# A change to a kernel

A Trainium2 kernel in raw Bass. Each change is traced through the code before it is run; then its result is given, and at the end why.

## The inputs

From the reference program:

~~~python
D_MODEL = 2048
BATCH = 1
SEQ = 256
DEPTH = 1
ATTN_HEAD_DIM = 128
ATTN_HEADS = D_MODEL // ATTN_HEAD_DIM
ATTN_WIDTH = ATTN_HEADS * ATTN_HEAD_DIM
MOBA_BLOCK = 256
MOBA_TOPK = 3
QUERY_CHUNK = 32
SSM_EXPAND = 2
SSM_INNER = SSM_EXPAND * D_MODEL
SSM_HEAD_DIM = 64
SSM_HEADS = SSM_INNER // SSM_HEAD_DIM
SSM_GROUPS = 8
SSM_STATE = 128
SSM_CONV = 4
SSM_CHUNK = 128
SSM_CONV_DIM = SSM_INNER + 2 * SSM_GROUPS * SSM_STATE
N_BRANCHES = 2
D_FF = 4 * D_MODEL
IN_SPLITS = (ATTN_WIDTH, ATTN_WIDTH, ATTN_WIDTH, SSM_INNER, SSM_CONV_DIM, SSM_HEADS, N_BRANCHES * D_MODEL)
IN_COLS = 3 * ATTN_WIDTH + SSM_INNER + SSM_CONV_DIM + SSM_HEADS + N_BRANCHES * D_MODEL
EPS = 1e-6
NEG_INF = -1e30
kernel_name = "hybrid_moba_ssd_gated_block"
_drawn_inputs = setup_inputs
def setup_inputs(seed: int = 0) -> dict:
    key = jax.random.key(seed)
    ks = jax.random.split(key, 18)
    f32 = jnp.float32
    def normal(k, shape, scale):
        return jax.random.normal(k, shape, f32) * scale
    x = normal(ks[0], (BATCH, SEQ, D_MODEL), 1.0)
    mix_norm_w = 1.0 + normal(ks[1], (DEPTH, D_MODEL), 0.02)
    w_in = normal(ks[2], (DEPTH, D_MODEL, IN_COLS), D_MODEL ** -0.5)
    q_norm_w = 1.0 + normal(ks[3], (DEPTH, ATTN_HEAD_DIM), 0.02)
    k_norm_w = 1.0 + normal(ks[4], (DEPTH, ATTN_HEAD_DIM), 0.02)
    conv_w = normal(ks[5], (DEPTH, SSM_CONV, SSM_CONV_DIM), SSM_CONV ** -0.5)
    conv_b = normal(ks[6], (DEPTH, SSM_CONV_DIM), 0.01)
    dt0 = jnp.exp(jax.random.uniform(ks[7], (DEPTH, SSM_HEADS), f32, math.log(1e-3), math.log(1e-1)))
    dt_bias = dt0 + jnp.log(-jnp.expm1(-dt0))
    a_log = jnp.log(jax.random.uniform(ks[8], (DEPTH, SSM_HEADS), f32, 1.0, 16.0))
    d_skip = 1.0 + normal(ks[9], (DEPTH, SSM_HEADS), 0.02)
    ssm_norm_w = 1.0 + normal(ks[10], (DEPTH, SSM_INNER), 0.02)
    w_attn_out = normal(ks[11], (DEPTH, ATTN_WIDTH, D_MODEL), ATTN_WIDTH ** -0.5)
    w_ssm_out = normal(ks[12], (DEPTH, SSM_INNER, D_MODEL), SSM_INNER ** -0.5)
    w_out = normal(ks[13], (DEPTH, D_MODEL, D_MODEL), D_MODEL ** -0.5)
    mlp_norm_w = 1.0 + normal(ks[14], (DEPTH, D_MODEL), 0.02)
    w_up = normal(ks[15], (DEPTH, D_MODEL, D_FF), D_MODEL ** -0.5)
    w_down = normal(ks[16], (DEPTH, D_FF, D_MODEL), D_FF ** -0.5)
    return {"x": x, "mix_norm_w": mix_norm_w, "w_in": w_in, "q_norm_w": q_norm_w, "k_norm_w": k_norm_w,
            "conv_w": conv_w, "conv_b": conv_b, "dt_bias": dt_bias, "a_log": a_log, "d_skip": d_skip,
            "ssm_norm_w": ssm_norm_w, "w_attn_out": w_attn_out, "w_ssm_out": w_ssm_out, "w_out": w_out,
            "mlp_norm_w": mlp_norm_w, "w_up": w_up, "w_down": w_down}
def setup_inputs(seed=0):
    import zlib
    import numpy as np
    out = dict(_drawn_inputs(seed))
    spreads = {}
    factors = {'mix_norm_w': 3.267,
     'q_norm_w': 8.0,
     'k_norm_w': 8.0,
     'conv_b': 7.886,
     'd_skip': 200.0,
     'ssm_norm_w': 16.128,
     'mlp_norm_w': 10.126}
    for name, (base, spread) in spreads.items():
        noise = np.random.default_rng([zlib.crc32(name.encode()), seed]).standard_normal(out[name].shape)
        drawn = base * np.exp(spread * noise) if base else spread * noise
        out[name] = __import__('jax').numpy.asarray(drawn.astype(out[name].dtype))
    for name, factor in factors.items():
        out[name] = (out[name] * factor).astype(out[name].dtype)
    return out
~~~

## The kernel

This version passes the check below. Parts that the changes do not touch are left out, as marked.

~~~python
import concourse.bass as bass
from concourse import mybir
from contextlib import ExitStack
D = 2048
T = 256
P = 128
NTOK = T // P
HD = 128
NH = D // HD
INNER = 2 * D
SHD = 64
SNH = INNER // SHD
# ... lines 13 to 22 left out
COLS = 512
KT = D // P
UK = 2
US = KT // UK
# ... lines 27 to 32 left out
B_GATE = 40
B_SSM = 44
B_OUT = 52
B_MLP = 56
def build(nc, x, mix_norm_w, w_in, q_norm_w, k_norm_w, conv_w, conv_b, dt_bias, a_log, d_skip, ssm_norm_w,
          w_attn_out, w_ssm_out, w_out, mlp_norm_w, w_up, w_down, out):
# ... lines 39 to 44 stand in the diff
    x, w_in, w_attn_out, w_ssm_out = x[0], w_in[0], w_attn_out[0], w_ssm_out[0]
    w_out, w_up, w_down, out = w_out[0], w_up[0], w_down[0], out[0]
    ctx = ExitStack()
    with ctx:
        BASE = 16512
        KB = 1024
        at = {"RAW": 0, "HI": 16 * KB, "LO": 32 * KB, "A": 48 * KB, "B": 80 * KB, "C": 112 * KB, "D": 144 * KB,
              "E": 164 * KB, "W": 180 * KB}
        def sb(name, region, off, shape, dt=f32):
            return nc.alloc_sbuf_tensor_at(name, shape, dt, offset=BASE + at[region] + off)
# ... lines 55 to 64 left out
        hT_hi = sb("hT_hi", "B", 0, [P, KT, T], f32r)
        hT_lo = sb("hT_lo", "B", 16 * KB, [P, KT, T], f32r)
# ... lines 67 to 78 left out
        fT_hi = sb("fT_hi", "C", 0, [P, KT, T], f32r)
        fT_lo = sb("fT_lo", "C", 16 * KB, [P, KT, T], f32r)
# ... lines 81 to 92 left out
        arow = sb("arow", "W", 8 * KB, [P, HG, P])
        M = sb("M", "W", 0, [P, HG, P])
        zs = sb("zs", "W", 4 * KB, [P, NTOK, COLS])
        xf = sb("xf", "W", 12 * KB, [P, HG, SHD])
        xd = sb("xd", "W", 14 * KB, [P, HG, SHD])
        yoff = sb("yoff", "W", 16 * KB, [P, HG, SHD])
        BTg = sb("BTg", "W", 18 * KB, [P, T])
        CTg = sb("CTg", "W", 19 * KB, [P, T])
        cb01 = sb("cb01", "W", 20 * KB, [P, P])
        cbm = sb("cbm", "W", 20 * KB + 512, [P, P])
        dtT = sb("dtT", "W", 0, [P, T])
        la = sb("la", "W", 1 * KB, [P, NTOK, SNH])
        y_st = [sb(f"y_st{i}", "W", 4 * KB * i, [P, NTOK, GW]) for i in range(2)]
        blank = sb("blank", "W", 4 * KB, [P, P])
# ... lines 107 to 112 stand in the diff
            for s in shape[1:]:
                n *= s
            t = sb(name, "W", woff[0], shape, dt)
            woff[0] += -(-n // 32) * 32
            return t
        ident = small("ident", [P, P])
        tri = small("tri", [P, P])
        strict = small("strict", [P, P])
        tri_mid = sb("tri_mid", "W", 13 * KB, [P, P])
# ... lines 122 to 138 left out
        acumT = sb("acumT", "W", 12 * KB, [P, T])
# ... lines 140 to 150 left out
        assert BASE + at["W"] + woff[0] <= 229344, (woff[0], 229344 - BASE - at["W"])
# ... lines 152 to 156 left out
        ps = [ctx.enter_context(nc.psum_tensor(f"ps{i}", [P, 512], f32)) for i in range(8)]
        SETS = [(ps[0], ps[1]), (ps[2], ps[3]), (ps[4], ps[5])]
        def sem(name):
            return ctx.enter_context(nc.semaphore(name))
# ... lines 161 to 255 left out
        x_again = sem("x_again")
        h_sq = sem("h_sq")
        h_T = sem("h_T")
        hT_hi_done = sem("hT_hi_done")
        hT_lo_done = sem("hT_lo_done")
        hsum_done = sem("hsum_done")
# ... lines 262 to 268 stand in the diff
        last_tile0 = sem("last_tile0")
        last_tile1 = sem("last_tile1")
# ... lines 271 to 276 stand in the diff
            shape[axis] = n
            return a.to_broadcast(shape)
        def heads(ap, n):
            return ap.rearrange("p (h d) -> p h d", h=n)
        def later(n):
            return not (isinstance(n, int) and n == 0)
        block = ctx.enter_context(nc.Block())
        @block.sync
        def _(sp):
            def load_block(b, w, row0, col0):
                for s in range(SLOTS if isinstance(b, int) and b == 0 else 0, US):
# ... lines 288 to 309 left out
            with sp.Fori(1, 4) as g:
# ... lines 311 to 313 left out
            with sp.Fori(0, 4) as m:
                load_block(B_CONV + m, w_in, 0, XBC0 + INNER + m * COLS)
            with sp.Fori(0, 8) as m:
                load_block(B_CONV + 4 + m, w_in, 0, XBC0 + m * COLS)
            def load_rows(n, g, c):
                if later(n):
# ... lines 320 to 335 left out
            with sp.Fori(2, 5) as j1:
                ssd_loads(j1)
            with sp.Fori(0, 4) as j:
                load_block(B_GATE + j, w_in, 0, GATE0 + D + j * COLS)
            with sp.Fori(0, 4) as j:
                load_block(B_SSM + 2 * j, w_ssm_out, 0, j * COLS)
                load_block(B_SSM + 2 * j + 1, w_ssm_out, D, j * COLS)
            with sp.Fori(0, 4) as j:
                load_block(B_OUT + j, w_out, 0, j * COLS)
            with sp.Fori(0, 4) as q:
                with sp.Fori(0, 4) as u:
                    load_block(B_MLP + 8 * q + u, w_up, 0, q * D + u * COLS)
                with sp.Fori(0, 4) as d:
# ... lines 349 to 359 left out
        def _(pe):
            mm = nc.tensor.matmul
            def transpose(dst, src):
                return nc.tensor.transpose(dst, src, ident[:, :])
            def first_unit(hi, lo):
                for kk in range(UK):
# ... lines 366 to 371 left out
                    for t in range(NTOK):
                        last = mm(SETS[0][t][:, :], hi[:, kk, t * P:(t + 1) * P], wlo[0][:, kk, :], start=False,
                                  stop=False)
                last.then_inc(unit_used, 1)
            def stream(b, k, uses, hi, lo, kt0=0, ready=None, after=None, first=None, from_unit=0):
                if later(uses):
                    pe.wait_ge(set_free[k], uses)
                for s in range(from_unit, US):
                    if ready:
                        ready(s)
# ... lines 382 to 384 left out
                    for t in range(NTOK):
                        for kk in range(UK):
# ... lines 387 to 392 left out
                            last = mm(dst, xl, whi[sl][:, kk, :], start=False, stop=(s == US - 1 and kk == UK - 1))
                        if first and t == 0 and s == US - 1:
                            last.then_inc(first, 1)
                    last.then_inc(unit_used, 1)
                    for f in (after or {}).get(s, ()):
# ... lines 398 to 406 left out
            def x_transposes(i):
                def f():
# ... lines 409 to 411 left out
                    for kk in range(2):
                        for t in range(NTOK):
                            kt = 2 * i + kk
                            last = transpose(ps[x_bank(i, kk)][:, kk * T + t * P:kk * T + (t + 1) * P],
                                             x_in[:, t, kt * P:(kt + 1) * P])
                    last.then_inc(x_T, 1)
# ... lines 418 to 422 left out
                def f():
                    pe.wait_ge(normed, 2 * n + 2)
                    if later(n):
                        pe.wait_ge(probT_ready, n)
                    transpose(ps[7][:, P:2 * P], prob[:, 0:P])
                    transpose(ps[7][:, 2 * P:3 * P], prob[:, P:2 * P])
                    transpose(ps[7][:, 0:P], prob[:, 2 * P:3 * P]).then_inc(p_T, 1)
# ... lines 430 to 452 left out
                def f():
                    if later(n):
                        pe.wait_ge(aT_lo_done, n)
                    mm(ps[6][:, 0:T], qT[:, hh, P:T], kT[:, hh, :], start=True, stop=True)
                    mm(ps[6][:, T:T + P], qT[:, hh, 0:P], kT[:, hh, 0:P], start=True, stop=True).then_inc(scores, 1)
                return f
            def qk_transposes(g):
                def f():
                    for i, (st, (ba, bb)) in enumerate(((q_st, SETS[0]), (k_st, SETS[1]))):
                        pe.wait_ge(qk_normed, 2 * g + i + 1)
                        pe.wait_ge(set_free[i], g + 1)
                        for hh in range(4):
                            for t in range(NTOK):
                                o = (hh % 2) * T + t * P
                                last = transpose((ba, bb)[hh // 2][:, o:o + P], st[:, t, hh * HD:(hh + 1) * HD])
                        last.then_inc(qk_T, 1)
                return f
            def par_transposes():
# ... lines 471 to 474 left out
                for i in range(2):
                    last = nc.tensor.transpose(ps[4][:, 128 * (i + 1):128 * (i + 1) + 96], prow[0:96, 1 + i, :],
                                               ident[0:96, 0:96])
                last.then_inc(par_T, 1)
            def dt_matmuls():
# ... lines 480 to 484 left out
                for kt in range(1, KT):
                    last = mm(ps[6][:, 0:T], dtw_hl[:, kt, :], xT_hi[:, kt, :], start=False, stop=(kt == KT - 1))
                last.then_inc(dt_mm, 1)
            def dt_transposes():
                pe.wait_ge(dtT_ready, 1)
                for t in range(NTOK):
                    last = transpose(ps[7][:, t * P:(t + 1) * P], dtT[:, t * P:(t + 1) * P])
                last.then_inc(dt_back, 1)
            def decay_matmuls():
# ... lines 494 to 499 left out
                for c in range(NTOK):
                    last = mm(ps[6][0:SNH, T + c * P:T + (c + 1) * P], la[:, c, :], tri_mid[:, :], start=True,
                              stop=True)
                last.then_inc(dec_mm, 1)
# ... lines 504 to 508 left out
            stream(B_QKV, 0, 0, xT_hi, xT_lo, ready=lambda s: pe.wait_ge(xT_lo_done, 2 * s + 2), after=a, from_unit=1)
# ... lines 510 to 524 left out
            def conv_T(m, i, staged, backs):
                def f():
# ... lines 527 to 533 left out
                    for c in range(4):
                        for t in range(NTOK):
                            o = (c % 2) * T + t * P
                            last = transpose(ps[4 + c // 2][:, o:o + P], c_st[i][:, t, c * P:(c + 1) * P])
                    last.then_inc(c_T, 1)
                return f
            def conv_back(m, src):
                def f():
                    pe.wait_ge(c_silu, m + 1)
                    for t in range(NTOK):
                        for c in range(4):
                            last = transpose(ps[4 + t][:, c * P:(c + 1) * P], src[:, c, t * P:(t + 1) * P])
                    last.then_inc(c_back, 1)
# ... lines 547 to 555 left out
            stream(B_CONV, 0, 4, xT_hi, xT_lo, after=a[0])
            pe.wait_ge(qkT_ready, 8)
            stream(B_CONV + 1, 1, 4, xT_hi, xT_lo, after=conv_after(0, 0, 5, 0, more=a[1]))
            stream(B_CONV + 2, 0, 5, xT_hi, xT_lo, after=conv_after(1, 1, 5, 0, more=a[2]))
            stream(B_CONV + 3, 1, 5, xT_hi, xT_lo, after=conv_after(2, 0, 6, 0))
            stream(B_CONV + 4, 0, 6, xT_hi, xT_lo, after=conv_after(3, 1, 6, 0))
            with pe.Fori(0, 3) as i:
                stream(B_CONV + 5 + 2 * i, 1, 6 + i, xT_hi, xT_lo, after=conv_after(4 + 2 * i, 0, 7 + i, 2 * i, cT))
                stream(B_CONV + 6 + 2 * i, 0, 7 + i, xT_hi, xT_lo, after=conv_after(5 + 2 * i, 1, 7 + i, 1 + 2 * i, cT))
            stream(B_CONV + 11, 1, 9, xT_hi, xT_lo, after=conv_after(10, 0, 10, 6, cT))
            def ssd_off(n, g):
                def f():
                    pe.wait_ge(xf_ready, n)
                    pe.wait_ge(cb01_ready, g + 1)
                    if later(g):
                        pe.wait_ge(yo_done, g)
                    mm(ps[7][:, :], cb01[:, :], xd[:, :, :].rearrange("p h d -> p (h d)"), start=True,
                       stop=True).then_inc(off_mm, 1)
                return f
            def ssd_y(n, c, g):
                def f():
# ... lines 577 to 580 left out
                    for hh in range(HG):
                        last = mm(ps[6][:, hh * SHD:(hh + 1) * SHD], M[:, hh, :], xf[:, hh, :], start=True,
                                  stop=True)
                    last.then_inc(y_mm, 1)
                return f
            def ssd_after(n, c, g):
                def seg():
                    pe.wait_ge(g_copied, g + 1)
                    if later(n):
# ... lines 590 to 592 left out
                if later(n):
# ... lines 594 to 599 left out
            def ssd_blocks(j):
                b = B_SSD + 4 * j
                stream(b, 0, 10 + 2 * j, xT_hi, xT_lo, after=ssd_after(4 * j, 0, 2 * j))
                stream(b + 1, 1, 10 + 2 * j, xT_hi, xT_lo, after=ssd_after(4 * j + 1, 1, 2 * j))
                stream(b + 2, 0, 11 + 2 * j, xT_hi, xT_lo, after=ssd_after(4 * j + 2, 0, 2 * j + 1))
                stream(b + 3, 1, 11 + 2 * j, aT_hi, aT_lo, after=ssd_after(4 * j + 3, 1, 2 * j + 1))
            ssd_blocks(0)
            with pe.Fori(1, 4) as j:
                ssd_blocks(j)
            def y_transposes(G, i):
                def f():
                    pe.wait_ge(y_copied, G + 1)
                    for c in range(4):
                        for t in range(NTOK):
                            o = (c % 2) * T + t * P
                            last = transpose(ps[4 + 2 * i + c // 2][:, o:o + P], y_st[i][:, t, c * P:(c + 1) * P])
                    last.then_inc(y_T, 1)
                return f
            with pe.Fori(0, 2) as i:
                for k in range(2):
                    jb = 2 * i + k
                    G = 2 * jb
                    stream(B_GATE + jb, k, 18 + i, xT_hi, xT_lo,
                           after={2: [y_transposes(G, 0)], 6: [y_transposes(G + 1, 1)]})
            def m_transposes(j):
                def f():
                    pe.wait_ge(m_ready, j + 1)
                    if later(j):
                        pe.wait_ge(gT_lo_done, 2 * j)
                    for c in range(4):
                        for t in range(NTOK):
                            o = (c % 2) * T + t * P
                            last = transpose(ps[4 + c // 2][:, o:o + P], m_st[:, t, c * P:(c + 1) * P])
                    last.then_inc(m_T, 1)
                return f
            stream(B_SSM, 0, 20, sT_hi, sT_lo, ready=lambda s: pe.wait_ge(sT_lo_done, 2 * s + 2))
            stream(B_SSM + 1, 1, 20, sT_hi, sT_lo, kt0=KT, ready=lambda s: pe.wait_ge(sT_lo_done, KT + 2 * s + 2))
            def ssm_out(j):
                stream(B_SSM + 2 * j, 0, 20 + j, sT_hi, sT_lo, after={3: [m_transposes(j - 1)]})
                stream(B_SSM + 2 * j + 1, 1, 20 + j, sT_hi, sT_lo, kt0=KT)
            ssm_out(1)
            with pe.Fori(2, 4) as j:
                ssm_out(j)
            def h_transposes(j):
                def f():
                    pe.wait_ge(set_free[j % 2], 25 + j // 2)
                    ba = 6 if j % 2 == 0 else 4
# ... lines 647 to 650 left out
                    for c in range(4):
                        for t in range(NTOK):
                            o = (c % 2) * T + t * P
                            last = transpose(ps[ba + c // 2][:, o:o + P],
                                             h[:, t, j * COLS + c * P:j * COLS + (c + 1) * P])
                    last.then_inc(h_T, 1)
                return f
            def merged_ready(s):
                if s == 0:
                    pe.wait_ge(gT_lo_done, 6)
                if s == 6:
                    pe.wait_ge(gT_lo_done, 8)
# ... lines 663 to 681 stand in the diff
                if s == 6:
                    pe.wait_ge(hT_lo_done, KT)
            def mlp(q):
# ... lines 685 to 700 stand in the diff
            with pe.Fori(1, 4) as q:
                mlp(q)
        @block.scalar
        def _(act):
            A = nc.scalar.activation
            def split(b, s):
# ... lines 707 to 709 left out
                if not (isinstance(b, int) and b == 0 and s < SLOTS):
                    act.wait_ge(unit_used, US * b + s - SLOTS + 1)
                A(whi[s % SLOTS][:, :, :], raw[s % SLOTS][:, :, :], ACT.Copy).then_inc(hi_ready, 1)
            def steps(b, work=None, last=False, early=None):
                for s in range(US):
                    for f in (early or {}).get(s, ()):
                        f()
                    if not (last and s + LEAD >= US):
# ... lines 718 to 728 left out
            A(gss[:, :], ident[:, 0:2], ACT.Copy)
            act.wait_ge(mix_T, 1)
            A(par[:, 0:KT], ps[0][:, 0:KT], ACT.Copy).then_inc(mix_ready, 1)
            act.wait_ge(mix_ready, 1)
            def x_hi(i):
                def f(kks=(0, 1)):
                    act.wait_ge(x_T, i + 1)
                    for kk in kks:
                        kt = 2 * i + kk
                        A(xT_hi[:, kt, :], ps[x_bank(i, kk)][:, kk * T:(kk + 1) * T], ACT.Copy,
                          scale=par[:, MIX_C + kt:MIX_C + kt + 1]).then_inc(xT_hi_done, 1)
# ... lines 740 to 742 left out
            A(whi[0][:, 0, :], raw[0][:, 0, :], ACT.Copy).then_inc(half_hi, 1)
            x_hi(0)((1,))
            act.wait_ge(raw_in[0], 16)
            A(whi[0][:, 1, :], raw[0][:, 1, :], ACT.Copy).then_inc(hi_ready, 1)
# ... lines 747 to 752 left out
            def dtw_round():
                act.wait_ge(dtw_loaded, 16)
                A(dtw_hl[:, :, 0:SNH], dtw[:, :, :], ACT.Copy).then_inc(dtw_hi_done, 1)
            def par_copy():
                act.wait_ge(par_T, 1)
                A(par[:, MLP_C:CW_C], ps[4][:, 0:CW_C - MLP_C], ACT.Copy)
                A(par[:, CW_C:CW_C + 96], ps[4][:, 128:224], ACT.Copy)
                A(par[:, CW_C + 96:NPAR], ps[4][:, 256:352], ACT.Copy).then_inc(par_ready, 1)
            def evac_qk(g, i, st):
                def f():
                    block_done(B_QKV + 3 * g + i)
                    if isinstance(g, int) and g == 0:
# ... lines 765 to 767 left out
                    A(st[:, 0, :], SETS[i][0][:, :], ACT.Copy, scale=rstd1[:, 0:1])
                    A(st[:, 1, :], SETS[i][1][:, :], ACT.Copy, scale=rstd1[:, 1:2]).then_inc(set_free[i], 1)
                return f
            def evac_v(g):
                def f():
                    block_done(B_QKV + 3 * g + 2)
                    if later(g):
                        act.wait_ge(pv, 4 * g)
                    A(v_st[:, 0, :], SETS[2][0][:, :], ACT.Copy, scale=rstd1[:, 0:1])
                    A(v_st[:, 1, :], SETS[2][1][:, :], ACT.Copy, scale=rstd1[:, 1:2]).then_inc(set_free[2], 1)
                return f
            def evac_qkT(g):
                def f():
                    for i, (dst, w) in enumerate(((qT, QN_C), (kT, KN_C))):
                        act.wait_ge(qk_T, 2 * g + i + 1)
                        act.wait_ge(const_ready, 2)
                        if later(g):
                            act.wait_ge(scores, 4 * g)
                        A(dst[:, 0:2, :], heads(SETS[i][0][:, :], 2), ACT.Copy, scale=par[:, w:w + 1])
                        A(dst[:, 2:4, :], heads(SETS[i][1][:, :], 2), ACT.Copy, scale=par[:, w:w + 1]) \
                            .then_inc(qkT_ready, 1)
                return f
            def at_exp(n):
                def f():
                    act.wait_ge(maxed, 2 * n + 2)
                    if later(n):
                        act.wait_ge(normed, 2 * n)
                    A(prob[:, 0:T], prob[:, 0:T], ACT.Exp, bias=negmax[:, 0:1], accum_out=psum_[:, 0:1])
                    A(prob[:, T:T + P], prob[:, T:T + P], ACT.Exp, bias=negmax[:, 1:2],
                      accum_out=psum_[:, 1:2]).then_inc(expd, 1)
                return f
            def at_copy(n):
                def f():
                    act.wait_ge(p_T, n + 1)
                    if later(n):
                        act.wait_ge(pv, n)
                    A(probT[:, :], ps[7][:, 0:3 * P], ACT.Copy).then_inc(probT_ready, 1)
                return f
            def at_hi(n):
                def f():
                    act.wait_ge(pv, n + 1)
                    A(aT_hi[:, bass.ds(n, 1), :].rearrange("p a t -> p (a t)"), ps[6][:, 0:T], ACT.Copy) \
                        .then_inc(aT_hi_done, 1)
# ... lines 811 to 820 left out
            def dt_chain():
                act.wait_ge(dt_back, 1)
                act.wait_ge(rstd1_ready, 1)
                for t in range(NTOK):
                    A(dts[0][:, t, :], ps[7][:, t * P:t * P + SNH], ACT.Copy, scale=rstd1[:, t:t + 1])
                    i = A(dts[6][:, t, :], ps[7][:, t * P + SNH:(t + 1) * P], ACT.Copy, scale=rstd1[:, t:t + 1])
# ... lines 827 to 833 left out
            def dtT_copy():
                act.wait_ge(dt_mm, 1)
                A(dtT[:, :], ps[6][:, 0:T], ACT.Copy).then_inc(dtT_ready, 1)
# ... lines 837 to 858 left out
            def conv_evac(m, k, i):
                def f():
                    block_done(B_CONV + m)
                    if not (isinstance(m, int) and m < 2):
                        act.wait_ge(c_T, m - 1)
                    A(c_st[i][:, 0, :], SETS[k][0][:, :], ACT.Copy, scale=rstd1[:, 0:1])
                    A(c_st[i][:, 1, :], SETS[k][1][:, :], ACT.Copy, scale=rstd1[:, 1:2]).then_inc(set_free[k], 1)
# ... lines 866 to 879 left out
                def f():
                    act.wait_ge(c_tap, 12 * m + 12)
                    A(dst, cacc[:, :, :], ACT.Silu).then_inc(c_silu, 1)
                return f
            def conv_out(m):
                def f():
                    g = m - 4
                    act.wait_ge(c_back, g + 1)
                    A(xs[:, bass.ds(g, 1), 0, :].rearrange("p a n -> p (a n)"), ps[4][:, :], ACT.Copy)
                    A(xs[:, bass.ds(g, 1), 1, :].rearrange("p a n -> p (a n)"), ps[5][:, :], ACT.Copy) \
                        .then_inc(c_out, 1)
# ... lines 891 to 906 left out
            with act.Fori(0, 3) as i:
# ... lines 908 to 911 left out
                def f():
                    act.wait_ge(seg_done, n + 1)
                    A(M[:, :, :], M[:, :, :], ACT.Exp).then_inc(dec_done, 1)
                return f
            def z_sigmoid(b, g):
                def f():
                    block_done(b)
                    if later(g):
                        act.wait_ge(yz_done, g)
                        act.wait_ge(ysq_done, 2 * g)
                    for t in range(NTOK):
                        A(zs[:, t, :], SETS[0][t][:, :], ACT.Sigmoid, scale=rstd1[:, t:t + 1]).then_inc(z_sig, 1)
                return f
            def agate(b, j):
                def f():
                    block_done(b)
                    for t in range(NTOK):
                        i = A(merged[:, t, bass.ds(j * COLS, COLS)], SETS[1][t][:, :], ACT.Sigmoid,
                              scale=rstd1[:, t:t + 1])
                    i.then_inc(set_free[1], 1)
                return f
            def y_squares(g):
                def f():
                    act.wait_ge(yz_done, g + 1)
                    if later(g):
                        act.wait_ge(yrs_done, g)
                    for t in range(NTOK):
                        A(zs[:, t, :], xs[:, bass.ds(g, 1), t, :].rearrange("p a n -> p (a n)"), ACT.Square,
                          accum_out=gss[:, t:t + 1]).then_inc(ysq_done, 1)
                return f
            def ssd_blocks(j):
# ... lines 943 to 945 left out
                if later(j):
# ... lines 947 to 954 left out
            with act.Fori(1, 4) as j:
                ssd_blocks(j)
            def sgate_evac(b, k, j):
                def f():
                    block_done(b)
                    for t in range(NTOK):
                        i = A(sgate[:, t, bass.ds(j * COLS, COLS)], SETS[k][t][:, :], ACT.Sigmoid,
                              scale=rstd1[:, t:t + 1])
                    i.then_inc(set_free[k], 1)
                return f
            def s_hi(G, i):
                def f():
                    act.wait_ge(y_T, G + 1)
                    for c in range(4):
                        A(sT_hi[:, bass.ds(4 * G + c, 1), :].rearrange("p a t -> p (a t)"),
                          ps[4 + 2 * i + c // 2][:, (c % 2) * T:(c % 2 + 1) * T], ACT.Copy,
                          scale=sw[i][:, c:c + 1]).then_inc(sT_hi_done, 1)
                return f
            with act.Fori(0, 2) as i:
# ... lines 974 to 977 left out
            def half_evac(j):
                def f():
                    block_done(B_SSM + 2 * j)
                    if later(j):
                        act.wait_ge(m_step, 3 * j)
                    for t in range(NTOK):
                        i = A(s_half[:, t, :], SETS[0][t][:, :], ACT.Copy)
                    i.then_inc(set_free[0], 1)
                return f
            def g_hi(j):
                def f():
                    act.wait_ge(m_T, j + 1)
                    for i in range(2):
                        A(gT_hi[:, bass.ds(4 * j + 2 * i, 2), :], heads(ps[4 + i][:, :], 2), ACT.Copy) \
                            .then_inc(gT_hi_done, 1)
# ... lines 993 to 995 left out
            with act.Fori(1, 4) as j:
# ... lines 997 to 1002 left out
                def f():
                    act.wait_ge(set_free[j % 2], 25 + j // 2)
                    act.wait_ge(h_sq, 2 * j)
                    for t in range(NTOK):
                        A(zs[:, t, :], h[:, t, j * COLS:(j + 1) * COLS], ACT.Square,
                          accum_out=hss[:, t, j:j + 1]).then_inc(h_sq, 1)
                return f
            def h_hi(j):
                def f():
                    act.wait_ge(h_T, j + 1)
                    ba = 6 if j % 2 == 0 else 4
                    for c in range(4):
                        kt = 4 * j + c
                        A(hT_hi[:, kt, :], ps[ba + c // 2][:, (c % 2) * T:(c % 2 + 1) * T], ACT.Copy,
                          scale=par[:, MLP_C + kt:MLP_C + kt + 1]).then_inc(hT_hi_done, 1)
                return f
            steps(B_OUT, {2: [g_hi(3), reload_x]})
            for j in range(1, 4):
                steps(B_OUT + j, {1: [h_squares(j - 1)], 2: [h_hi(j - 1)]})
            def relu(b, k, n):
# ... lines 1023 to 1041 stand in the diff
                for u in range(4):
                    w = {7: [relu(b + u, u % 2, 4 * q + u)]}
# ... lines 1044 to 1058 stand in the diff
        def _(dve):
            V = nc.vector
            def split(b, s):
                if s >= US:
                    b, s = b + 1, s - US
                dve.wait_ge(hi_ready, US * b + s + 1)
                V.tensor_tensor(wlo[s % SLOTS][:, :, :], raw[s % SLOTS][:, :, :], fp(whi[s % SLOTS][:, :, :]),
                                ALU.subtract).then_inc(lo_ready, 1)
            def steps(b, work=None, last=False, early=None):
                for s in range(US):
                    for f in (early or {}).get(s, ()):
                        f()
                    if not (last and s + LEAD >= US):
# ... lines 1072 to 1078 left out
            def x_lo(i):
                def f(kks=(0, 1)):
                    for kk in kks:
                        kt = 2 * i + kk
                        dve.wait_ge(xT_hi_done, 2 * i + 2 if i else kk + 1)
                        V.scalar_tensor_tensor(xT_lo[:, kt, :], ps[x_bank(i, kk)][:, kk * T:(kk + 1) * T],
                                               par[:, MIX_C + kt:MIX_C + kt + 1], fp(xT_hi[:, kt, :]), ALU.mult,
                                               ALU.subtract).then_inc(xT_lo_done, 1)
# ... lines 1087 to 1089 left out
            V.tensor_tensor(wlo[0][:, 0, :], raw[0][:, 0, :], fp(whi[0][:, 0, :]), ALU.subtract).then_inc(half_lo, 1)
            x_lo(0)((1,))
            dve.wait_ge(hi_ready, 1)
            V.tensor_tensor(wlo[0][:, 1, :], raw[0][:, 1, :], fp(whi[0][:, 1, :]), ALU.subtract).then_inc(lo_ready, 1)
# ... lines 1094 to 1096 left out
            def dtw_rest():
                dve.wait_ge(dtw_hi_done, 1)
                V.tensor_tensor(dtw_hl[:, :, SNH:2 * SNH], dtw[:, :, :], fp(dtw_hl[:, :, 0:SNH]), ALU.subtract) \
# ... lines 1100 to 1143 left out
            def qk_sums(g, i):
                def f():
                    n = 2 * g + i
                    dve.wait_ge(qk_sq, n + 1)
                    if later(n):
# ... lines 1149 to 1154 left out
                def f():
                    n = 2 * g + i
                    dve.wait_ge(qk_rstd, n + 1)
                    v = st[:, :, :].rearrange("p t (h d) -> p (t h) d", d=HD)
                    V.tensor_tensor(v, v, over(rqk[:, :], 2, HD), ALU.mult).then_inc(qk_normed, 1)
                return f
            def at_bias(n, hh):
                def f():
                    dve.wait_ge(scores, n + 1)
                    if hh == 0:
                        dve.wait_ge(slope_done, (n // 4 if isinstance(n, int) else slope_group[0]) + 1)
                    if later(n):
# ... lines 1167 to 1179 left out
                def f():
                    dve.wait_ge(expd, n + 1)
                    V.reciprocal(pinv[:, :], psum_[:, :]).then_inc(inv_done, 1)
                    dve.wait_ge(inv_done, n + 1)
                    V.tensor_scalar(prob[:, 0:T], prob[:, 0:T], pinv[:, 0:1], None, ALU.mult).then_inc(normed, 1)
                    V.tensor_scalar(prob[:, T:T + P], prob[:, T:T + P], pinv[:, 1:2], None, ALU.mult) \
                        .then_inc(normed, 1)
                return f
            def at_lo(n):
                def f():
                    dve.wait_ge(aT_hi_done, n + 1)
                    V.tensor_tensor(aT_lo[:, bass.ds(n, 1), :].rearrange("p a t -> p (a t)"), ps[6][:, 0:T],
                                    fp(aT_hi[:, bass.ds(n, 1), :].rearrange("p a t -> p (a t)")),
                                    ALU.subtract).then_inc(aT_lo_done, 1)
# ... lines 1194 to 1255 left out
            def ssd_seg(n, c, g):
                def f():
# ... lines 1258 to 1260 left out
                    V.tensor_tensor(M[:, :, :], arow[:, :, :], over(acum[:, c, bass.ds(g * HG, HG)], 2, P),
                                    ALU.subtract).then_inc(seg_raw, 1)
# ... lines 1263 to 1266 left out
                def f():
                    dve.wait_ge(cb_mm, n + 1)
                    V.tensor_tensor(cbm[:, :], ps[6][:, 0:P], tri[:, :], ALU.mult).then_inc(cbm_done, 1)
                    if c == 0:
                        if later(g):
                            dve.wait_ge(off_mm, g)
                        V.tensor_copy(cb01[:, :], ps[6][:, P:T]).then_inc(cb01_ready, 1)
                return f
            def ssd_M(n):
                def f():
                    dve.wait_ge(cbm_done, n + 1)
                    dve.wait_ge(dec_done, n + 1)
                    V.tensor_tensor(M[:, :, :], M[:, :, :], over(cbm[:, :], 1, HG), ALU.mult) \
                        .then_inc(M_ready, 1)
                return f
            def ssd_y(n, c, g):
                def f():
# ... lines 1284 to 1286 left out
                    if c == 1:
                        dve.wait_ge(off_mm, g + 1)
                        V.tensor_tensor(yoff[:, :, :], heads(ps[7][:, :], HG),
# ... lines 1290 to 1296 left out
                def f():
                    for t in range(NTOK):
                        dve.wait_ge(z_sig, 2 * g + 2)
                        i = V.scalar_tensor_tensor(zs[:, t, :], SETS[0][t][:, :], rstd1[:, t:t + 1], zs[:, t, :],
                                                   ALU.mult, ALU.mult)
                    i.then_inc(set_free[0], 1)
                return f
            def y_gated(g, k):
                def f():
                    dve.wait_ge(y_done, g + 1)
                    dve.wait_ge(set_free[0], 11 + g)
                    v = xs[:, bass.ds(g, 1), :, :].rearrange("p a t n -> p (a t) n")
                    V.tensor_tensor(v, v, zs[:, :, :], ALU.mult).then_inc(yz_done, 1)
                return f
            def y_norm(g):
                def f():
                    dve.wait_ge(ysq_done, 2 * g + 2)
                    if later(g):
# ... lines 1315 to 1322 left out
                def f():
                    block_done(b)
                    dve.wait_ge(set_free[1], 11 + 2 * j)
                    for t in range(NTOK):
                        v = merged[:, t, bass.ds(j * COLS, COLS)]
                        i = V.tensor_tensor(v, v, SETS[1][t][:, :], ALU.mult)
                    i.then_inc(set_free[1], 1)
                return f
            def ssd_blocks(j):
# ... lines 1332 to 1334 left out
                if later(j):
# ... lines 1336 to 1347 left out
            with dve.Fori(1, 4) as j:
                ssd_blocks(j)
            def s_lo(G, i):
                def f():
                    for half in range(2):
                        dve.wait_ge(sT_hi_done, 4 * G + 2 * half + 2)
                        for cc in range(2):
                            c = 2 * half + cc
                            V.scalar_tensor_tensor(
                                sT_lo[:, bass.ds(4 * G + c, 1), :].rearrange("p a t -> p (a t)"),
                                ps[4 + 2 * i + half][:, cc * T:(cc + 1) * T], sw[i][:, c:c + 1],
                                fp(sT_hi[:, bass.ds(4 * G + c, 1), :].rearrange("p a t -> p (a t)")),
                                ALU.mult, ALU.subtract).then_inc(sT_lo_done, 1)
                return f
            with dve.Fori(0, 4) as jb:
                steps(B_GATE + jb, {2: [s_lo(2 * jb, 0)], 6: [s_lo(2 * jb + 1, 1)]})
            def merge_ssm(j):
                def f():
                    block_done(B_SSM + 2 * j + 1)
                    dve.wait_ge(set_free[0], 21 + j)
                    if later(j):
# ... lines 1369 to 1377 left out
            def g_lo(j):
                def f():
                    for i in range(2):
                        dve.wait_ge(gT_hi_done, 2 * j + i + 1)
                        V.tensor_tensor(gT_lo[:, bass.ds(4 * j + 2 * i, 2), :], heads(ps[4 + i][:, :], 2),
                                        fp(gT_hi[:, bass.ds(4 * j + 2 * i, 2), :]), ALU.subtract) \
                            .then_inc(gT_lo_done, 1)
# ... lines 1385 to 1387 left out
            with dve.Fori(1, 4) as j:
# ... lines 1389 to 1399 left out
            def h_lo(j):
                def f():
                    ba = 6 if j % 2 == 0 else 4
                    for half in range(2):
                        dve.wait_ge(hT_hi_done, 4 * j + 2 * half + 2)
                        for cc in range(2):
                            kt = 4 * j + 2 * half + cc
                            V.scalar_tensor_tensor(hT_lo[:, kt, :], ps[ba + half][:, cc * T:(cc + 1) * T],
                                                   par[:, MLP_C + kt:MLP_C + kt + 1], fp(hT_hi[:, kt, :]),
                                                   ALU.mult, ALU.subtract).then_inc(hT_lo_done, 1)
                return f
            steps(B_OUT, {2: [g_lo(3)], 7: [h_add(0)]})
            for j in range(1, 4):
                steps(B_OUT + j, {2: [h_lo(j - 1)], 7: [h_add(j)]})
            def h_mean():
                dve.wait_ge(h_sq, 8)
# ... lines 1416 to 1429 stand in the diff
                    if last:
                        dve.wait_ge(t0_used, 4)
                        v = h[:, 0, d * COLS:(d + 1) * COLS]
                        V.tensor_tensor(v, v, SETS[d % 2][0][:, :], ALU.add).then_inc(last_tile0, 1)
                        block_done(B_MLP + 8 * q + 4 + d)
                        v = h[:, 1, d * COLS:d * COLS + T]
# ... lines 1436 to 1441 left out
                        v = h[:, t, d * COLS:(d + 1) * COLS]
                        i = V.tensor_tensor(v, v, SETS[d % 2][t][:, :], ALU.add)
                    i.then_inc(set_free[d % 2], 1)
                return f
            def mlp(q, end=False):
# ... lines 1447 to 1456 stand in the diff
            with dve.Fori(1, 3) as q:
                mlp(q)
            mlp(3, end=True)
        @block.gpsimd
        def _(pool):
            G = nc.gpsimd
# ... lines 1463 to 1473 left out
            G.tensor_tensor(tri_mid[:, :], tri[:, :], tri[:, P // 2 - 1:P // 2].to_broadcast([P, P]), ALU.subtract) \
# ... lines 1475 to 1506 left out
            def qk_work(g, i, st):
                n = 2 * g + i
                pool.wait_ge(set_free[i], g + 1)
                if later(n):
# ... lines 1511 to 1514 left out
                if later(n):
# ... lines 1516 to 1520 left out
            with pool.Fori(1, 4) as g:
                qk_work(g, 0, q_st)
                qk_work(g, 1, k_st)
            def conv_par(m, cb_):
                if later(m):
# ... lines 1526 to 1532 left out
            with pool.Fori(0, 8) as m:
                conv_par(4 + m, m)
            def ssd(n, c, g):
                if later(n):
                    pool.wait_ge(y_mm, n)
                xg = heads(xs[:, bass.ds(g, 1), c, :].rearrange("p a n -> p (a n)"), HG)
# ... lines 1539 to 1548 left out
            def y_rstd(g):
                pool.wait_ge(yms_done, g + 1)
                if later(g):
# ... lines 1552 to 1557 left out
            def ssd_groups(j):
                ssd(4 * j, 0, 2 * j)
                if later(j):
# ... lines 1561 to 1567 left out
            with pool.Fori(1, 4) as j:
# ... lines 1569 to 1578 left out
            with pool.Fori(1, 4) as j:
# ... lines 1580 to 1588 left out
            with pool.Fori(0, 4) as q:
                for u in range(4):
                    pool.wait_ge(set_free[u % 2], 27 + 4 * q + u // 2)
                    G.tensor_tensor(r_st[:, :, :], r_st[:, :, :], r_st[:, :, :], ALU.mult).then_inc(r_ready, 1)
# ... lines 1593 to 1608 left out
~~~

## The check

Each version is built for the chip and then run in the instruction-level simulator with its race detector on. The run must end, and the outputs must be finite and agree with the reference within bounds. A version can fail by a data race, a semaphore race, a deadlock, NaN or inf, wrong values, a read of memory that it has not written, or a refusal by the build. The simulator fills memory that was never written with NaN and refuses most reads of bytes that still belong to an earlier tile.

## Change 1, to the kernel above

~~~diff
--- before.py
+++ after.py
@@ -39,6 +39,7 @@
     f32 = mybir.dt.float32
     f32r = mybir.dt.float32r
     i32 = mybir.dt.int32
+    u16 = mybir.dt.uint16
     ALU = mybir.AluOpType
     ACT = mybir.ActivationFunctionType
     AX = mybir.AxisListType
@@ -107,6 +108,9 @@
         s_half = sb("s_half", "W", 0, [P, NTOK, COLS])
         m_st = sb("m_st", "W", 8 * KB, [P, NTOK, COLS])
         r_st = sb("r_st", "W", 0, [P, NTOK, COLS])
+        r_half = sb("r_half", "W", 4 * KB, [P, 2, NTOK, COLS], u16)
+        f_half = sb("f_half", "W", 8 * KB, [P, 2, 4, T], u16)
+        f_st = sb("f_st", "W", 12 * KB, [P, 4, T])
         woff = [21 * KB]
         def small(name, shape, dt=f32):
             n = 4
@@ -262,7 +266,9 @@
         hms_done = sem("hms_done")
         rstd2_ready = sem("rstd2_ready")
         r_ready = sem("r_ready")
-        r_T = sem("r_T")
+        r_halved = sem("r_halved")
+        r_turned = sem("r_turned")
+        f_joined = sem("f_joined")
         fT_hi_done = sem("fT_hi_done")
         fT_lo_done = sem("fT_lo_done")
         t0_used = sem("t0_used")
@@ -271,6 +277,8 @@
         stored = sem("stored")
         def fp(ap):
             return ap.bitcast(f32)
+        def halves(ap):
+            return ap.bitcast(u16).rearrange("p (n a) -> p a n", a=2)
         def over(ap, axis, n):
             a = ap.unsqueeze(axis)
             shape = list(a.shape)
@@ -663,19 +671,6 @@
             stream(B_OUT, 0, 24, gT_hi, gT_lo, ready=merged_ready, after={2: [m_transposes(3)]})
             for j in range(1, 4):
                 stream(B_OUT + j, j % 2, 24 + j // 2, gT_hi, gT_lo, after={2: [h_transposes(j - 1)]})
-            def r_transposes(q, u):
-                def f():
-                    n = 4 * q + u
-                    pe.wait_ge(r_ready, n + 1)
-                    ba = 4 + 2 * (u % 2)
-                    if not (isinstance(n, int) and n < 2):
-                        pe.wait_ge(fT_lo_done, 2 * n - 2)
-                    for c in range(4):
-                        for t in range(NTOK):
-                            o = (c % 2) * T + t * P
-                            last = transpose(ps[ba + c // 2][:, o:o + P], r_st[:, t, c * P:(c + 1) * P])
-                    last.then_inc(r_T, 1)
-                return f
             def h_ready(s):
                 if s == 0:
                     pe.wait_ge(hT_lo_done, 12)
@@ -685,16 +680,15 @@
                 b = B_MLP + 8 * q
                 for u in range(4):
                     if later(q) or u:
-                        stream(b + u, u % 2, 26 + 4 * q + u // 2, hT_hi, hT_lo,
-                               after={3: [r_transposes(q, u - 1)]} if u else None)
+                        stream(b + u, u % 2, 26 + 4 * q + u // 2, hT_hi, hT_lo)
                     else:
                         stream(b, 0, 26, hT_hi, hT_lo, ready=h_ready, after={1: [h_transposes(3)]})
                 def ff_ready(s):
                     if s == 0:
-                        pe.wait_ge(fT_lo_done, 8 * q + 6)
+                        pe.wait_ge(fT_lo_done, 4 * q + 3)
                     if s == 6:
-                        pe.wait_ge(fT_lo_done, 8 * q + 8)
-                stream(b + 4, 0, 28 + 4 * q, fT_hi, fT_lo, ready=ff_ready, after={3: [r_transposes(q, 3)]})
+                        pe.wait_ge(fT_lo_done, 4 * q + 4)
+                stream(b + 4, 0, 28 + 4 * q, fT_hi, fT_lo, ready=ff_ready)
                 for d in range(1, 4):
                     stream(b + 4 + d, d % 2, 28 + 4 * q + d // 2, fT_hi, fT_lo, first=t0_used if d == 3 else None)
             mlp(0)
@@ -1023,19 +1017,32 @@
                 def f():
                     block_done(b)
                     if later(n):
-                        act.wait_ge(r_T, n)
+                        act.wait_ge(r_halved, n)
                     else:
                         act.wait_ge(rstd2_ready, 1)
                     for t in range(NTOK):
                         i = A(r_st[:, t, :], SETS[k][t][:, :], ACT.Relu, scale=rstd2[:, t:t + 1])
                     i.then_inc(set_free[k], 1)
                 return f
+            def r_turn(n):
+                def f():
+                    act.wait_ge(r_ready, n + 1)
+                    if later(n):
+                        act.wait_ge(r_turned, 64 * n)
+                    A(r_half[:, :, :, :].rearrange("p a t n -> p a (t n)"), halves(r_st[:, :, :].rearrange("p t n -> p (t n)")),
+                      ACT.Copy).then_inc(r_halved, 1)
+                    act.wait_ge(r_halved, n + 1)
+                    if later(n):
+                        act.wait_ge(f_joined, n)
+                    for a in range(2):
+                        for t in range(NTOK):
+                            act.dma_start_transpose(f_half[:, a, :, t * P:(t + 1) * P], r_half[:, a, t, :]) \
+                                .then_inc(r_turned, 16)
+                return f
             def f_hi(n, u):
                 def f():
-                    act.wait_ge(r_T, n + 1)
-                    for i in range(2):
-                        A(fT_hi[:, 4 * u + 2 * i:4 * u + 2 * i + 2, :], heads(ps[4 + 2 * (u % 2) + i][:, :], 2),
-                          ACT.Copy).then_inc(fT_hi_done, 1)
+                    act.wait_ge(f_joined, n + 1)
+                    A(fT_hi[:, 4 * u:4 * u + 4, :], f_st[:, :, :], ACT.Copy).then_inc(fT_hi_done, 1)
                 return f
             def mlp(q, end=False):
                 b = B_MLP + 8 * q
@@ -1044,15 +1051,14 @@
                     if not later(q) and u == 0:
                         w[1] = [h_hi(3), h_squares(3)]
                     if u:
-                        w[3] = [f_hi(4 * q + u - 1, u - 1)]
+                        w[0] = [r_turn(4 * q + u - 1)]
+                        w[4] = [f_hi(4 * q + u - 1, u - 1)]
                     steps(b + u, w)
-                steps(b + 4, {3: [f_hi(4 * q + 3, 3)]})
+                steps(b + 4, {0: [r_turn(4 * q + 3)], 4: [f_hi(4 * q + 3, 3)]})
                 for d in range(1, 4):
                     steps(b + 4 + d, last=end and d == 3)
-            mlp(0)
-            with act.Fori(1, 3) as q:
-                mlp(q)
-            mlp(3, end=True)
+            for q in range(4):
+                mlp(q, end=(q == 3))
             act.wait_ge(set_free[1], 42)
             act.dma_start(out[P:T, 3 * COLS + T:4 * COLS], h[:, 1, 3 * COLS + T:4 * COLS]).then_inc(stored, 16)
         @block.vector
@@ -1416,14 +1422,19 @@
                 V.tensor_reduce(hs2[:, :], hss[:, :, :], AX.X, ALU.add).then_inc(hsum_done, 1)
                 dve.wait_ge(hsum_done, 1)
                 V.tensor_scalar(hs2[:, :], hs2[:, :], 1.0 / D, EPS, ALU.mult, ALU.add).then_inc(hms_done, 1)
+            def f_join(n):
+                def f():
+                    dve.wait_ge(r_turned, 64 * n + 64)
+                    if later(n):
+                        dve.wait_ge(fT_lo_done, n)
+                    V.tensor_copy(halves(f_st[:, :, :].rearrange("p c t -> p (c t)")),
+                                  f_half[:, :, :, :].rearrange("p a c t -> p a (c t)")).then_inc(f_joined, 1)
+                return f
             def f_lo(n, u):
                 def f():
-                    for i in range(2):
-                        dve.wait_ge(fT_hi_done, 2 * n + i + 1)
-                        V.tensor_tensor(fT_lo[:, 4 * u + 2 * i:4 * u + 2 * i + 2, :],
-                                        heads(ps[4 + 2 * (u % 2) + i][:, :], 2),
-                                        fp(fT_hi[:, 4 * u + 2 * i:4 * u + 2 * i + 2, :]), ALU.subtract) \
-                            .then_inc(fT_lo_done, 1)
+                    dve.wait_ge(fT_hi_done, n + 1)
+                    V.tensor_tensor(fT_lo[:, 4 * u:4 * u + 4, :], f_st[:, :, :], fp(fT_hi[:, 4 * u:4 * u + 4, :]),
+                                    ALU.subtract).then_inc(fT_lo_done, 1)
                 return f
             def h_down(q, d, last=False):
                 def f():
@@ -1447,10 +1458,10 @@
                 b = B_MLP + 8 * q
                 for u in range(4):
                     if later(q) or u:
-                        steps(b + u, {3: [f_lo(4 * q + u - 1, u - 1)]} if u else None)
+                        steps(b + u, {3: [f_join(4 * q + u - 1)], 4: [f_lo(4 * q + u - 1, u - 1)]} if u else None)
                     else:
                         steps(b, {1: [h_lo(3)], 2: [h_mean]})
-                steps(b + 4, {3: [f_lo(4 * q + 3, 3)], 7: [h_down(q, 0)]})
+                steps(b + 4, {3: [f_join(4 * q + 3)], 4: [f_lo(4 * q + 3, 3)], 7: [h_down(q, 0)]})
                 for d in range(1, 4):
                     steps(b + 4 + d, {7: [h_down(q, d, end and d == 3)]}, last=end and d == 3)
             mlp(0)
~~~

### Trace

1. Hunks in order.
- `u16` is named.
- Three W tiles are added: `r_half` at 4 KB, `f_half` at 8 KB and `f_st` at 12 KB.
- Semaphore `r_T` goes. `r_halved`, `r_turned` and `f_joined` come.
- `halves` views fp32 as two u16 planes.
- On PE, `r_transposes` is deleted, with its use of banks 4 to 7. `ff_ready` waits for 4q+3 and 4q+4.
- On ACT, `relu` waits on `r_halved`, `r_turn` is new, `f_hi` reads `f_st` in one instruction, work slots move to 0 and 4, and the q loop is unrolled in Python.
- On DVE, `f_join` is new at slot 3, and `f_lo` reads `f_st` at slot 4.

2. Sizes. `r_st` is 2·512·4 = 4096 bytes, W 0 to 4 KB. `r_half` is 2·2·512·2 = 4096, 4 to 8 KB. `f_half` is 2·4·256·2 = 4096, 8 to 12 KB. `f_st` is 4·256·4 = 4096, 12 to 16 KB. Small tiles begin at `woff = [21 * KB]`. The four are mutually disjoint and add nothing to the W total.

3. Do earlier tenants still live there?
- 4 to 8 KB holds `zs`, last written by `h_squares(3)` in slot 1 of block B_MLP. `h_mean` waits `h_sq` 8, and `relu` 0 waits `rstd2_ready`. The lines from `hms_done` to `rstd2_ready` are left out, but the names chain. `r_turn(0)` comes after `relu` 0.
- 8 to 12 KB holds `m_st`, last read by `m_transposes(3)`. `g_hi(3)` on ACT waits `m_T` 4 before any MLP work.
- 12 to 16 KB holds `xf`, `xd`, `tri_mid` and `acumT`, all of the SSD and decay phases; the PE reads of `xf`, `xd` and `tri_mid` DVE has waited for by `off_mm` and later block counts.
- Some declarations are left out (67 to 78, 81 to 92), so an unseen W tenant cannot be excluded.

4. Are the halves carried exactly? `halves` gives [P, 2, 1024] u16 with element step 2. The ACT Copy writes `r_half` as [P, 2, 1024], the same shape. The Trainium skill gives ScalarE fp32 internals, and an integer up to 65535 converts to fp32 and back without loss. NaN-like bit patterns never arise, since each half is read as an integer. The DVE copy is likewise below 2^24. Both ends are SBUF, so the narrow PSUM write rule does not apply.

5. Index map. The transpose takes `r_half[:, a, t, :]`, [128, 512], into `f_half[:, a, :, t*P:(t+1)*P]`, [128, 4, 128]. With 128-column blocks, f_half[p,a,c,128t+j] = r_half[j,a,t,128c+p]. `f_join` writes plane a of `f_st[p, c, 128t+j]`. The old route put transposed chunk c at column (c%2)·T + t·P of its bank, giving the same [c, T] order. Plane a goes back to the byte position it came from.

6. Is the DMA legal? It is issued from ACT, which is HWDGE. The element is 2 bytes, there are 128 partitions, and the destination is SBUF. The destination start is BASE 16512 = 32·516 plus multiples of 256 bytes, so 32-byte aligned. No other transposing stream appears in printed code, and all four come from ACT, one stream under the skill's DMA page. Whether the builder takes a three-dimensional destination is not stated; its element count, 512·128, matches.

7. Semaphore `r_turned`. Each n adds 4·16 = 64. For n=0 DVE waits 64, n=1 waits 128, n=15 waits 1024. Can increments of n+1 fill the count for n? Transposes of n+1 are issued after `act.wait_ge(f_joined, n)` with n one higher, and that join itself waited the full earlier total. Only full totals are waited on, so partial completion cannot pass.

8. Reuse of `r_st`. `relu(1)` waits `r_halved` 1, the copy's read of n=0. The in-place square by Pool was waited for by `r_ready` 1 ahead of that copy. Pool's square n=1 waits on `set_free[1]` 27, raised by the relu. `set_free` increments are unchanged in count.

9. Reuse of `r_half`: the copy for n waits `r_turned` 64n, so all four old reads are complete. The DMA then waits `r_halved` n+1, so the queue does not run ahead of the ACT write. `f_half`: the wait on `f_joined` n covers DVE's read.

10. Reuse of `f_st`: `f_join(n)` waits `fT_lo_done` n. That is `f_lo(n-1)`, which had waited `fT_hi_done` n, so ACT's read is over as well. `f_hi(n)` waits `f_joined` n+1, and `f_lo(n)` waits `fT_hi_done` n+1. Each stage now increments once, matching the single instruction. Both inputs of `f_lo` start at partition 0.

11. Deleting the PE transposes removed a hidden guard: `r_T` used to tell ACT that the former down projection had finished reading `fT_hi`. Is that lost? For q=1, n=4: `relu(b, 0, 4)` runs after `block_done(B_MLP+8)`, whose units PE issues after the four down blocks of q=0. The tensor page says matmuls complete in order, so those reads are finished. `f_hi(4)` follows on ACT, and `f_lo(4)` inherits the order through `fT_hi_done`. The guard survives by that route.

12. PE counts. Unit s uses kt 2s and 2s+1. Units 0 to 5 need kt 0 to 11, that is n=4q..4q+2, and the wait 4q+3 is right. Unit 6 needs n=4q+3, and the wait is 4q+4. For q=3 these are 15 and 16, and the total is 16.

13. Is there a cycle? In block b+4, ACT slot 0 needs `r_ready` 4q+4, from Pool's square after the relu in slot 7 of b+3. DVE slot 3 needs the DMAs. ACT slot 4 needs the join, and DVE slot 4 needs `f_hi`. PE can finish units 0 to 5 before it waits. ACT's split for slot 4 needs `unit_used` up to 4+LEAD−SLOTS+1 within the block, at most 6 unless LEAD exceeds SLOTS+1; both constants are left out, but a lead beyond the slots would make no sense. Slot 3 to slot 4 is forward on both engines. At u=0 of q+1 no transfer is pending.

14. Loop forms. ACT now has Python ints, so `later(q)` and `last=end and d == 3` hold for q=0 and q=3. DVE keeps `Fori(1, 3)`, where `64 * n + 64` is an affine expression. Its slices use Python u. A leftover use of `r_T` in unseen lines cannot be checked; all printed uses are removed.

15. Banks 4 to 7: `h_transposes(3)` uses 4 and 5, read by `h_hi(3)` and `h_lo(3)`, and nothing writes them afterwards. No new collision arises.

16. Weighing: no ordering or value fault was found. The riskiest new access is the DMA write of `f_half` from `r_half`. It is closed by `act.wait_ge(r_halved, n + 1)`, `act.wait_ge(f_joined, n)` and DVE's `r_turned` wait. Residual risk is a builder refusal of the transpose's shape, or an unseen tenant. The forecast is a pass.

Verdict before the run: it passes the check (chance of passing: 77 in 100).

### Result

The version passed the check. It also gave the right result on a Trainium2 chip.

## Why change 1 passed

A near version read memory that it had not written, or went out of bounds:

~~~text
RuntimeError: Attempt to read data for sbuf tensor r_words_115 (id: 72) accessed memory that's potentially conflicting with
  - r_st_114 (line 55, 
~~~

From that version to this one:

~~~diff
--- before.py
+++ after.py
@@ -109,9 +109,7 @@
         m_st = sb("m_st", "W", 8 * KB, [P, NTOK, COLS])
         r_st = sb("r_st", "W", 0, [P, NTOK, COLS])
-        r_words = sb("r_words", "W", 0, [P, NTOK * COLS, 2], u16)
         r_half = sb("r_half", "W", 4 * KB, [P, 2, NTOK, COLS], u16)
         f_half = sb("f_half", "W", 8 * KB, [P, 2, 4, T], u16)
         f_st = sb("f_st", "W", 12 * KB, [P, 4, T])
-        f_words = sb("f_words", "W", 12 * KB, [P, 4 * T, 2], u16)
         woff = [21 * KB]
         def small(name, shape, dt=f32):
@@ -280,4 +278,6 @@
         def fp(ap):
             return ap.bitcast(f32)
+        def halves(ap):
+            return ap.bitcast(u16).rearrange("p (n a) -> p a n", a=2)
         def over(ap, axis, n):
             a = ap.unsqueeze(axis)
@@ -1030,5 +1030,5 @@
                     if later(n):
                         act.wait_ge(r_turned, 64 * n)
-                    A(r_half[:, :, :, :].rearrange("p a t n -> p a (t n)"), r_words[:, :, :].rearrange("p n a -> p a n"),
+                    A(r_half[:, :, :, :].rearrange("p a t n -> p a (t n)"), halves(r_st[:, :, :].rearrange("p t n -> p (t n)")),
                       ACT.Copy).then_inc(r_halved, 1)
                     act.wait_ge(r_halved, n + 1)
@@ -1058,8 +1058,6 @@
                 for d in range(1, 4):
                     steps(b + 4 + d, last=end and d == 3)
-            mlp(0)
-            with act.Fori(1, 3) as q:
-                mlp(q)
-            mlp(3, end=True)
+            for q in range(4):
+                mlp(q, end=(q == 3))
             act.wait_ge(set_free[1], 42)
             act.dma_start(out[P:T, 3 * COLS + T:4 * COLS], h[:, 1, 3 * COLS + T:4 * COLS]).then_inc(stored, 16)
@@ -1430,5 +1428,5 @@
                     if later(n):
                         dve.wait_ge(fT_lo_done, n)
-                    V.tensor_copy(f_words[:, :, :].rearrange("p n a -> p a n"),
+                    V.tensor_copy(halves(f_st[:, :, :].rearrange("p c t -> p (c t)")),
                                   f_half[:, :, :, :].rearrange("p a c t -> p a (c t)")).then_inc(f_joined, 1)
                 return f
~~~

The easiest place to break is the 16-bit view of fp32 tiles. ACT must read the very bytes that Pool squared in `r_st`. DVE must fill the bytes that ACT and DVE then read as `f_st`. `return ap.bitcast(u16).rearrange("p (n a) -> p a n", a=2)` does this without a second tensor, so each access stays under the name that wrote the bytes.

The near version declared `r_words` at W offset 0, the bytes of `r_st`, and read it in `r_turn`. The message names that pair: a read of `r_words_115` conflicts with `r_st_114`. The message shows the check's rule: bytes written under one tensor are refused in most reads under another. `f_words` over `f_st` has the same form, but no run reached it.

The transfers are ordered too. The transposes wait for `r_halved` n+1 and `f_joined` n. The copy into `r_half` waits for `r_turned` 64n, and `f_join` for 64n+64: four transposes of 16 each, always the full total, as the DMA page requires. They are issued from ACT with 2-byte elements into SBUF, as that page demands. Each half is an integer up to 65535, exact through the fp32 internals of ScalarE and VectorE. The old read of `fT_hi` by PE is ordered before its rewrite by `block_done(b)` in `relu`.

The trace in hindsight. The forecast was right. Steps 4, 5, 7 and 9 decided it: exact halves, the index map, and waits on full totals. Step 4 used the `halves` view without asking under which name the bytes had been written, the one fault the near version shows; step 3 asked about earlier tenants only. Step 3 rested on left-out declarations and on the lines between `hms_done` and `rstd2_ready`, step 13 on the unprinted LEAD and SLOTS, and step 14 on unseen uses of `r_T`. The result settles step 6's doubt whether the builder takes the three-dimensional transpose destination, and the doubt about a leftover `r_T`. The chip run separately gave the right result.

To carry over. When a change reinterprets a tile at another element width, check that the view is a bitcast of the tensor that was written and not a second tensor allocated at the same offset, then check that every compute instruction that reads what a DMA wrote, or rewrites its source, is ordered behind a wait for the full DMA count, its own or one that another engine passed before signalling it.
